# A change to a kernel

A Trainium2 kernel in Tile for eight cores. Each change is traced through the code before it is run; then its result is given, and at the end why.

## The inputs

From the reference program:

~~~python
D_MODEL = 1024
BATCH = 1
SEQ = 256
DEPTH = 2
CHUNK = 64
MIX_WIDTH = D_MODEL
N_MIXERS = 4
GROUP_WIDTH = MIX_WIDTH // N_MIXERS
POOL_WINDOWS = (2, 4, 8, 16)
POOL_GROUP = GROUP_WIDTH // len(POOL_WINDOWS)
SGU_HEADS = 4
SGU_BLOCK = 128
SGU_HEAD_DIM = GROUP_WIDTH // SGU_HEADS
LRU_BLOCKS = 4
LRU_BLOCK_DIM = GROUP_WIDTH // LRU_BLOCKS
CONV_WIDTH = 4
LRU_C = 8.0
HGRN_HEADS = 4
HGRN_HEAD_DIM = GROUP_WIDTH // HGRN_HEADS
N_IN_SLICES = 9
IN_WIDTH = N_IN_SLICES * GROUP_WIDTH
D_FF = 7 * D_MODEL // 2
N_EXPERTS = 8
TOP_K = 2
N_DENSE = (DEPTH + 1) // 2
N_MOE = DEPTH // 2
EPS = 1e-6
MIN_FORGET = 1e-30
kernel_name = 'hybrid_stream_block'
~~~

The reference program's inputs, by name, type and shape, before any split over the cores:

~~~text
x: bfloat16 [1, 256, 1024]
c: bfloat16 [1, 1024]
w_mod: bfloat16 [2, 1024, 6144]
b_mod: bfloat16 [2, 6144]
norm_mix: bfloat16 [2, 1024]
norm_ffn: bfloat16 [2, 1024]
norm_final: bfloat16 [1024]
w_in: bfloat16 [2, 1024, 2304]
w_out: bfloat16 [2, 1024, 1024]
pool_w: bfloat16 [2, 4, 64, 64]
pool_scale: bfloat16 [2, 256]
pool_out_norm: bfloat16 [2, 256]
sgu_ws: bfloat16 [2, 4, 128, 128]
sgu_b: bfloat16 [2, 4, 128]
sgu_out_norm: bfloat16 [2, 256]
conv_w: bfloat16 [2, 4, 256]
conv_b: bfloat16 [2, 256]
lru_wa: bfloat16 [2, 4, 64, 64]
lru_ba: bfloat16 [2, 256]
lru_wx: bfloat16 [2, 4, 64, 64]
lru_bx: bfloat16 [2, 256]
lru_lambda: bfloat16 [2, 256]
lru_out_norm: bfloat16 [2, 256]
hgrn_gamma: bfloat16 [2, 256]
hgrn_out_norm: bfloat16 [2, 256]
ffn_w1: bfloat16 [1, 1024, 3584]
ffn_w3: bfloat16 [1, 1024, 3584]
ffn_w2: bfloat16 [1, 3584, 1024]
router_w: bfloat16 [1, 1024, 8]
router_b: bfloat16 [1, 8]
moe_w1: bfloat16 [1, 8, 1024, 3584]
moe_w3: bfloat16 [1, 8, 1024, 3584]
moe_w2: bfloat16 [1, 8, 3584, 1024]
~~~

## The kernel

This version passes the check below. Lines that stand in the diff are not repeated here, as marked.

~~~python
import numpy as np
import ml_dtypes
# ... lines 3 to 8 stand in the diff
OP = mybir.AluOpType
G8 = [list(range(8))]
H4 = ("core_a", "core_b")
A8 = ("core_a", "core_b", "hbm")
EPS = 1e-6
def input_shard_spec():
    return {
        "w_mod": (None, None, A8),
        "b_mod": (None, A8),
        "w_out": (None, None, A8),
        "pool_w": (None, H4, None, None),
        "pool_scale": (None, H4),
        "sgu_ws": (None, H4, None, None),
        "sgu_b": (None, H4, None),
        "conv_w": (None, None, H4),
        "conv_b": (None, H4),
        "lru_wa": (None, H4, None, None),
        "lru_ba": (None, H4),
        "lru_wx": (None, H4, None, None),
        "lru_bx": (None, H4),
        "lru_lambda": (None, H4),
        "hgrn_gamma": (None, H4),
        "ffn_w1": (None, None, A8),
        "ffn_w3": (None, None, A8),
        "ffn_w2": (None, A8, None),
        "moe_w1": (None, A8, None, None),
        "moe_w3": (None, A8, None, None),
        "moe_w2": (None, A8, None, None),
    }
def _tables():
    bf = ml_dtypes.bfloat16
    ident = np.eye(128, dtype=np.float32)
    pool = np.zeros((4, 128, 2, 256), np.float32)
    for g, win in enumerate((2, 4, 8, 16)):
        for t in range(256):
            n = min(t + 1, win)
            for s in range(t - n + 1, t + 1):
                pool[g, s % 128, s // 128, t] += 1.0 / n
            pool[g, t % 128, t // 128, t] -= 1.0
    s = np.arange(32)[:, None]
    t = np.arange(32)[None, :]
    m6 = np.zeros((128, 6, 32), np.float32)
    lv = [(s == t)]
    for L in (1, 2, 4, 8, 16):
        lv.append((s // (2 * L) == t // (2 * L)) & (s % (2 * L) < L) & (t % (2 * L) >= L))
    for i, m in enumerate(lv):
        m6[:, i, :] = np.tile(m.astype(np.float32), (4, 1))
    s = np.arange(128)[:, None]
    t = np.arange(128)[None, :]
    m2 = np.zeros((128, 2, 128), np.float32)
    for i, L in enumerate((32, 64)):
        m2[:, i, :] = (s // (2 * L) == t // (2 * L)) & (s % (2 * L) < L) & (t % (2 * L) >= L)
    qm = np.zeros((128, 4, 32), np.float32)
    for p in range(128):
        qm[p, p // 32, :] = 1.0
    tri = (s <= t).astype(np.float32)
    blk = (s // 64 == t // 64).astype(np.float32) / 256.0
    sel = np.zeros((128, 128), np.float32)
# ... lines 67 to 74 stand in the diff
    nc = tc.nc
    V, S, PE, GP, SP = nc.vector, nc.scalar, nc.tensor, nc.gpsimd, nc.sync
    out = outs[0]
    cnp, pnp = _tables()
# ... lines 79 to 85 stand in the diff
            return pool.tile(shape, dt, name=name, tag=name, **kw)
        S.preload_act_table_set("exp_and_others")
        sp_pid = SP.partition_id()
        sp_h = SP.snap(sp_pid // 2)
        v_pid = V.partition_id()
        v_h = V.snap(v_pid // 2)
        v_j = V.snap(v_pid % 2)
        xt = t_("xt", [128, 2, 1024], BF, cst)
        SP.dma_start(out=xt[:], in_=ins["x"][0].rearrange("(b p) d -> p b d", p=128))
        cw = cnp.shape[1]
        con = t_("con", [128, cw], BF, cst)
        S.dma_start(out=con[:], in_=ctab[:, :])
        o = 0
        ident = con[:, 0:128]; o = 128
        m6 = con[:, o:o + 192].rearrange("p (l t) -> p l t", l=6); o += 192
        m2 = con[:, o:o + 256].rearrange("p (l t) -> p l t", l=2); o += 256
        qm = con[:, o:o + 128].rearrange("p (q t) -> p q t", q=4); o += 128
# ... lines 103 to 136 stand in the diff
        def small(name, shape, src, eng, dt=BF):
            tl = t_(name, shape, dt, cst)
            eng.dma_start(out=tl[:], in_=src, allow_slow_non_contiguous=True) if False else eng.dma_start(out=tl[:], in_=src)
            return tl
        bmod = small("bmod", [128, 2, 6], ins["b_mod"][:, :].rearrange("l (m p) -> p l m", p=128), S)
        nmix = small("nmix", [128, 2, 8], ins["norm_mix"][:, :].rearrange("l (k p) -> p l k", p=128), S)
        nffn = small("nffn", [128, 2, 8], ins["norm_ffn"][:, :].rearrange("l (k p) -> p l k", p=128), S)
        nfin = small("nfin", [128, 8], ins["norm_final"][:].rearrange("(k p) -> p k", p=128), S)
        pw = small("pw", [64, 2, 64], ins["pool_w"][:, 0].rearrange("l i j -> i l j"), GP)
        psc = small("psc", [64, 2], ins["pool_scale"][:, :].rearrange("l c -> c l"), GP)
        ws = small("ws", [128, 2, 128], ins["sgu_ws"][:, 0].rearrange("l t s -> t l s"), GP)
        sgb = small("sgb", [1, 2, 128], ins["sgu_b"][:, 0:1].rearrange("l o t -> o l t"), GP)
        gain = t_("gain", [128, 2, 8], BF, cst)
        for m, nme in enumerate(("pool_out_norm", "sgu_out_norm", "lru_out_norm", "hgrn_out_norm")):
            for l in range(2):
                GP.dma_start(out=gain[(m % 2) * 64:(m % 2) * 64 + 64, l, m // 2::2],
                             in_=ins[nme][l].rearrange("(h q) -> q h", q=64))
        cvw = t_("cvw", [64, 2, 4], BF, cst)
        for l in range(2):
            GP.dma_start(out=cvw[:, l, :], in_=ins["conv_w"][l].rearrange("k c -> c k"))
        cvb = t_("cvb", [128, 2], BF, cst)
        for hf in range(2):
            GP.dma_start(out=cvb[hf * 64:hf * 64 + 64, :], in_=ins["conv_b"][:, :].rearrange("l c -> c l"))
        wax = t_("wax", [64, 2, 128], BF, cst)
        GP.dma_start(out=wax[:, :, 0:64], in_=ins["lru_wa"][:, 0].rearrange("l i j -> i l j"))
        GP.dma_start(out=wax[:, :, 64:128], in_=ins["lru_wx"][:, 0].rearrange("l i j -> i l j"))
        bax = t_("bax", [128, 2], BF, cst)
        GP.dma_start(out=bax[0:64, :], in_=ins["lru_ba"][:, :].rearrange("l c -> c l"))
        GP.dma_start(out=bax[64:128, :], in_=ins["lru_bx"][:, :].rearrange("l c -> c l"))
        lam = small("lam", [64, 2], ins["lru_lambda"][:, :].rearrange("l c -> c l"), GP)
        gam = small("gam", [64, 2], ins["hgrn_gamma"][:, :].rearrange("l c -> c l"), GP)
        rw = small("rw", [128, 8, 8], ins["router_w"][0].rearrange("(k p) e -> p k e", p=128), GP)
# ... lines 169 to 183 stand in the diff
        V.memset(onesk[:], 1.0 / 1024)
        ones64 = t_("ones64", [128, 64], BF, cst)
        V.memset(ones64[:], 1.0 / 64)
        xpad = t_("xpad", [64, 259], BF, cst)
        V.memset(xpad[:, 0:3], 0.0)
        RS1 = t_("RS1", [128, 256], BF, cst)
        V.memset(RS1[64:128, :], 1.0)
        onef = t_("onef", [128, 256], F32, cst)
        V.memset(onef[:], 1.0)
        def rsq(dst, src, tmp):
            S.activation(tmp, src, AF.Ln, bias=EPS)
            S.activation(dst, tmp, AF.Exp, scale=-0.5)
        def sil2(dst, th, x):
            V.scalar_tensor_tensor(dst, th, 1.0, x, OP.add, OP.mult)
        lamf = t_("lamf", [64, 2], F32, cst)
        V.tensor_copy(lamf[:], lam[:])
        la = t_("la", [64, 2], F32, cst)
        V.scalar_tensor_tensor(la[:], lamf[:], -1.0, lamf[:], OP.mult, OP.min)
        S.activation(la[:], la[:], AF.Exp)
        S.activation(la[:], la[:], AF.Ln, bias=1.0)
        V.tensor_scalar(lamf[:], lamf[:], 0.0, None, OP.min)
        c2 = t_("c2", [64, 2], F32, cst)
        V.tensor_sub(c2[:], lamf[:], la[:])
        V.tensor_scalar(c2[:], c2[:], 4.0, None, OP.mult)
        c16 = t_("c16", [64, 2], F32, cst)
        V.tensor_scalar(c16[:], c2[:], 2.0, None, OP.mult)
        baxh = t_("baxh", [128, 2], F32, cst)
        V.tensor_scalar(baxh[:], bax[:], 0.5, None, OP.mult)
        cvbf = t_("cvbf", [128, 2], F32, cst)
        V.tensor_copy(cvbf[:], cvb[:])
        pscf = t_("pscf", [64, 2], F32, cst)
        V.tensor_copy(pscf[:], psc[:])
        lbt = t_("lbt", [64, 1], F32, cst)
        V.tensor_sub(lbt[:], gam[:, 1:2], gam[:, 0:1])
        S.activation(lbt[:], lbt[:], AF.Tanh, scale=0.5)
        hc = t_("hc", [128, 4], F32, cst)
        V.tensor_scalar(hc[64:128, 0:1], lbt[:], -0.25, 0.25, OP.mult, OP.add)
        V.tensor_scalar(hc[64:128, 1:2], lbt[:], 0.25, 0.75, OP.mult, OP.add)
        V.tensor_scalar(hc[64:128, 2:3], lbt[:], 0.125, -0.125, OP.mult, OP.add)
        V.tensor_scalar(hc[64:128, 3:4], lbt[:], -0.125, 0.125, OP.mult, OP.add)
        cvwf = t_("cvwf", [64, 2, 4], F32, cst)
        V.tensor_copy(cvwf[:], cvw[:])
        cdg = t_("cdg", [64, 2, 4, 128], BF, cst)
        for l in range(2):
            for k in range(4):
                V.tensor_scalar(cdg[:, l, k, :], dup[0:64, :], cvwf[:, l, k:k + 1], None, OP.mult)
        wsT = t_("wsT", [128, 2, 128], BF, cst)
        for l in range(2):
            p_ = pp.tile([128, 1024], BF, name="psb", tag="ps")
            PE.transpose(p_[:, 0:128], ws[:, l, :], ident)
            V.tensor_mul(wsT[:, l, :], p_[:, 0:128], tri)
        xall = t_("xall", [128, 8, 256], BF, wk)
        for q in range(2):
            p_ = pp.tile([128, 1024], BF, name="psb", tag="ps")
            for kk in range(4):
                for b in range(2):
                    k = q * 4 + kk
                    PE.transpose(p_[:, kk * 256 + b * 128: kk * 256 + (b + 1) * 128], xt[:, b, k * 128:(k + 1) * 128], ident)
            V.tensor_copy(xall[:, q * 4:(q + 1) * 4, :], p_[:].rearrange("p (k t) -> p k t", k=4))
        xown = t_("xown", [128, 256], F32, cst)
        V.tensor_copy(xown[:], xall[:, bass.ds(v_pid, 1), :].rearrange("p o t -> p (o t)"))
        cps = pp.tile([128, 1024], BF, name="psb", tag="ps")
        PE.transpose(cps[:, 0:8], c8[:], ident[0:8, 0:8])
        cth = t_("cth", [128, 8], F32, cst)
        S.activation(cth[:], cps[:, 0:8], AF.Tanh, scale=0.5)
        cact = t_("cact", [128, 8], BF, cst)
        sil2(cact[:], cth[:], cps[:, 0:8])
        def collective(dst, src, repeat=None, rearrange=None, reduce=None):
            kw = dict(repeat=repeat) if repeat else (dict(rearrange=rearrange) if rearrange else dict(reduce=reduce, op=OP.add))
            with tc.collective(replica_groups=G8, shared_outs=[dst], shared_ins=[src] if reduce else [], sems=1) as cc:
                (r,) = cc.sems
                n = cc.remote_dma_broadcast_einops(dst, src, remote_sem=r, **kw)
                cc.wait_inc(r, n, acquire=[dst], acquire_for_writing=[src] if reduce else [])
        def do_mod(l, w):
            mp = ps()
            for m in range(6):
                for k in range(8):
                    PE.matmul(mp[:, m:m + 1], w[:, k, m * 128:(m + 1) * 128], cact[:, k:k + 1], start=(k == 0), stop=(k == 7))
            mo = t_(f"mo{l}", [128, 6], F32, cst)
            V.scalar_tensor_tensor(mo[:], mp[:, 0:6], 0.5, bmod[:, l, :], OP.mult, OP.add)
            mc = t_(f"mc{l}", [128, 8, 6], F32, cst)
            collective(mc[:], mo[:], repeat="R p m -> S p R m")
            mcf = mc[:].rearrange("p r m -> p (r m)")
            gc = t_(f"gc{l}", [128, 2, 8], F32, cst)
            V.scalar_tensor_tensor(gc[:, 0, :], mcf[:, 8:16], 1.0, nmix[:, l, :], OP.add, OP.mult)
# ... lines 269 to 283 stand in the diff
            for k in range(8):
                PE.matmul(p_[:, 0:256], onesk[:], sq[:, k, :], start=(k == 0), stop=(k == 7))
            r = t_("rstd", [128, 256], BF)
            rl = t_("rl", [128, 256])
            rsq(r[:], p_[:, 0:256], rl[:])
            return r
        def norm_h(src, gcol, shcol):
            r = rms_bcast(src, "n")
            h = t_("h", [128, 8, 256], BF)
            xr = t_("xr", [128, 8, 256], BF)
            for k in range(8):
                V.tensor_mul(xr[:, k, :], src[:, k, :], r[:])
                if k % 2 == 0:
                    S.activation(h[:, k, :], xr[:, k, :], AF.Identity, bias=shcol[:, k:k + 1], scale=gcol[:, k:k + 1])
                else:
                    V.tensor_scalar(h[:, k, :], xr[:, k, :], gcol[:, k:k + 1], shcol[:, k:k + 1], OP.mult, OP.add)
            return h
        def share_x():
            xs = t_("xs", [128, 256], BF)
            V.tensor_copy(xs[:], xown[:])
# ... lines 304 to 314 stand in the diff
                p_ = ps()
                for k in range(8):
                    PE.matmul(p_[:, 0:256], wf[:, k, i * 128:(i + 1) * 128], h[:, k, :], start=(k == 0), stop=(k == 7))
                return p_
            psC = feat(2)
            psB = feat(1)
            psT = []
            for b in range(2):
                p_ = ps()
                for k in range(8):
                    PE.matmul(p_[:, 0:384], h[:, k, b * 128:(b + 1) * 128], wtk[:, k, :], start=(k == 0), stop=(k == 7))
                psT.append(p_)
            psA = feat(0)
            y2 = t_("y2", [128, 2, 256], BF)
            tok = t_("tok", [128, 2, 128], BF)
            for b in range(2):
                S.copy(tok[:, b, :], psT[b][:, 256:384])
            S.preload_act_table_set("gelu_apprx_tanh_and_others")
            thC = t_("thC", [128, 256])
            S.activation(thC[:], psC[:, 0:256], AF.Tanh, scale=0.5)
            S.copy(xpad[:, 3:259], psB[0:64, 0:256])
            thg = t_("thg", [128, 256])
            S.activation(thg[64:128, :], psB[64:128, 0:256], AF.Tanh, scale=0.5)
            uu = t_("uu", [128, 256])
            S.activation(uu[:], psA[:, 0:256], AF.Gelu_apprx_tanh)
            vf = t_("vf", [128, 2, 256])
            for b in range(2):
                S.activation(vf[:, b, :], psT[b][:, 0:256], AF.Gelu_apprx_tanh)
            psX = ps()
            for k in range(4):
                PE.matmul(psX[:, 0:256], cdg[:, l, k, :], xpad[:, k:k + 256], start=(k == 0), stop=(k == 3))
            xc2 = t_("xc2", [128, 256])
            S.activation(xc2[64:128, :], psX[64:128, 0:256], AF.Identity, bias=cvbf[64:128, l:l + 1])
            xcb = t_("xcb", [64, 256], BF)
            V.tensor_scalar(xcb[:], psX[0:64, 0:256], cvbf[0:64, l:l + 1], None, OP.add)
            psG = ps()
            PE.matmul(psG[:, 0:256], wax[:, l, :], xcb[:], start=True, stop=True)
            thG = t_("thG", [128, 256])
            S.activation(thG[:], psG[:, 0:256], AF.Tanh, scale=0.5, bias=baxh[:, l:l + 1])
            S.preload_act_table_set("natural_log_exp_and_others")
            q2 = t_("q2", [64, 256])
            sil2(q2[:], thC[0:64, :], psC[0:64, 0:256])
            Fc = t_("Fc", [64, 256])
            kk = t_("kk", [64, 256])
            if l == 0:
                V.tensor_scalar(kk[:], thC[64:128, :], -0.25, 0.25, OP.mult, OP.add)
                V.tensor_scalar(Fc[:], thC[64:128, :], 0.5, 0.5, OP.mult, OP.add)
            else:
                V.tensor_scalar(Fc[:], thC[64:128, :], hc[64:128, 0:1], hc[64:128, 1:2], OP.mult, OP.add)
                V.tensor_scalar(kk[:], thC[64:128, :], hc[64:128, 2:3], hc[64:128, 3:4], OP.mult, OP.add)
            V.tensor_scalar(Fc[:], Fc[:], 1e-30, None, OP.max)
            Bc = t_("Bc", [64, 256])
# ... lines 367 to 374 stand in the diff
                for b in range(2):
                    for qd in range(4):
                        c0 = b * 128 + qd * 32
                        PE.matmul(pS[qd * 32:qd * 32 + 32, idx, b, :], lh[:, c0:c0 + 32], rh[:, c0:c0 + 32], start=True, stop=True)
            diag(0, kb, qb)
            ps2 = ps()
            p2 = ps2[:].rearrange("p (l b t) -> p l b t", l=2, b=2)
            ps3 = ps()
            L = 1
            idx = 1
            while L <= 128:
                QK = wk.tile([64, 256], BF, name="QK", tag="QK", bufs=3)
                def vw(tl):
                    return tl[:].rearrange("p (n s l) -> p n s l", s=2, l=L)
                nb = 128 // L
                V.tensor_mul(vw(QK)[:, :, 0, :], vw(kk)[:, :, 0, :], vw(Bc)[:, :, 0, :])
                V.tensor_mul(vw(QK)[:, :, 1, :], vw(q2)[:, :, 1, :], vw(Fc)[:, :, 1, :])
                if L < 128:
                    V.tensor_mul(vw(Bc)[:, :, 0, :], vw(Bc)[:, :, 0, :], vw(Fc)[:, :, 1, L - 1:L].to_broadcast([64, nb, L]))
                    V.tensor_mul(vw(Fc)[:, :, 1, :], vw(Fc)[:, :, 1, :], vw(Fc)[:, :, 0, L - 1:L].to_broadcast([64, nb, L]))
                if L <= 16:
                    diag(idx, QK, QK)
                elif L <= 64:
                    for b in range(2):
                        PE.matmul(p2[:, 0 if L == 32 else 1, b, :], QK[:, b * 128:(b + 1) * 128], QK[:, b * 128:(b + 1) * 128], start=True, stop=True)
                else:
                    PE.matmul(ps3[:, 0:128], QK[:, 0:128], QK[:, 128:256], start=True, stop=True)
                idx += 1
                L *= 2
            sm = t_("sm", [128, 6, 2, 32])
            V.tensor_mul(sm[:], pS, m6.unsqueeze(2).to_broadcast([128, 6, 2, 32]))
            sr = t_("sr", [128, 2, 32])
            V.tensor_reduce(sr[:], sm[:].rearrange("p l b t -> p b t l"), mybir.AxisListType.X, OP.add)
            Sd = t_("Sd", [128, 2, 4, 32], BF)
            for b in range(2):
# ... lines 410 to 415 stand in the diff
            for b in range(2):
                oo = psO[64:128, b * 128:(b + 1) * 128]
                vt = tok[:, b, 64:128]
                PE.matmul(oo, vt, s2[:, 0, b, :], start=True, stop=False)
                PE.matmul(oo, vt, s2[:, 1, b, :], start=False, stop=False)
                if b == 1:
                    PE.matmul(oo, tok[:, 0, 64:128], s3[:], start=False, stop=False)
                PE.matmul(oo, vt, Sd[:, b].rearrange("p q t -> p (q t)"), start=False, stop=True)
            sqo = t_("sqo", [128, 256], BF)
            S.activation(sqo[64:128, :], psO[64:128, 0:256], AF.Square)
            psN = ps()
            PE.matmul(psN[64:128, 0:256], ones64[64:128, :], sqo[64:128, :], start=True, stop=True)
            rso = t_("rso", [128, 256])
            rsq(rso[64:128, :], psN[64:128, 0:256], rso[64:128, :])
            sg = t_("sg", [128, 256])
# ... lines 431 to 470 stand in the diff
            collective(yg[:], ysd[:], repeat="R p t -> S p R t")
            sq = t_("sq", [128, 8, 256], BF)
            for r in range(8):
                if r % 2 == 0:
                    V.tensor_mul(sq[:, r, :], yg[:, r, :], yg[:, r, :])
                else:
                    S.activation(sq[:, r, :], yg[:, r, :], AF.Square)
            RS0 = t_("RS0", [128, 256], BF)
            for j in range(2):
                p_ = ps()
                for hh_ in range(4):
                    PE.matmul(p_[:, 0:256], blk, sq[:, 2 * hh_ + j, :], start=(hh_ == 0), stop=(hh_ == 3))
                if j == 0:
                    rl = t_("rl", [128, 256])
                    rsq(RS0[:], p_[:, 0:256], rl[:])
                else:
                    rl = t_("rl2", [64, 256])
                    rsq(RS1[0:64, :], p_[0:64, 0:256], rl[:])
            ys = t_("xr", [128, 8, 256], BF)
            psY = ps()
            for r in range(8):
                V.tensor_mul(ys[:, r, :], yg[:, r, :], (RS0 if r % 2 == 0 else RS1)[:])
                PE.matmul(psY[:, 0:256], wos[:, r, :], ys[:, r, :], start=(r == 0), stop=(r == 7))
            V.scalar_tensor_tensor(xown[:], psY[:, 0:256], go[:, 0:1], xown[:], OP.mult, OP.add)
            return share_x()
        def reduce_add(part, go):
            fo = t_("fo", [128, 256], BF)
# ... lines 498 to 509 stand in the diff
            for k in range(8):
                PE.matmul(p1[0:112, 0:256], f1[:, k, f * 112:(f + 1) * 112], h[:, k, :], start=(k == 0), stop=(k == 7))
            for k in range(8):
                PE.matmul(p3[0:112, 0:256], f3[:, k, f * 112:(f + 1) * 112], h[:, k, :], start=(k == 0), stop=(k == 7))
            s_ = wk.tile([128, 256], BF, name="sil", tag="sil", bufs=2)
            S.activation(s_[0:112, :], p1[0:112, 0:256], AF.Silu)
            V.tensor_mul(hid[:, f, :], p3[0:112, 0:256], s_[0:112, :])
        part = t_("yg", [128, 8, 256], BF)
        for d in range(8):
            p_ = ps()
            for f in range(4):
# ... lines 521 to 532 stand in the diff
            for k in range(8):
                PE.matmul(pl[:, 0:8], h[:, k, b * 128:(b + 1) * 128], rw[:, k, :], start=False, stop=(k == 7))
            lg = wk.tile([128, 8], F32, name="lg", tag="lg", bufs=2)
            V.tensor_copy(lg[:], pl[:, 0:8])
            mx = wk.tile([128, 8], F32, name="mx", tag="mx", bufs=2)
            V.max(mx[:], lg[:])
            lo = wk.tile([128, 4], F32, name="lo", tag="lo", bufs=2)
            V.tensor_copy(lo[:, 0:1], lg[:, bass.ds(v_pid, 1)])
            V.tensor_add(lo[:, 1:2], mx[:, 0:1], mx[:, 1:2])
# ... lines 542 to 581 stand in the diff
        nff = t_("nff", [128, 8], F32, cst)
        V.tensor_copy(nff[:], nfin[:])
        fin = t_("h", [128, 8, 256], BF)
        for k in range(8):
            V.scalar_tensor_tensor(fin[:, k, :], xa[:, k, :], nff[:, k:k + 1], r[:], OP.mult, OP.mult)
        ot = wk.tile([128, 2, 1024], BF, name="ot", tag="yg")
        for b in range(2):
            p_ = pp.tile([128, 1024], BF, name="psb", tag="ps")
            for k in range(8):
                PE.transpose(p_[:, k * 128:(k + 1) * 128], fin[:, k, b * 128:(b + 1) * 128], ident)
            (V.tensor_copy if b else S.copy)(ot[:, b, :], p_[:])
            SP.dma_start(out=out[0, b * 128:(b + 1) * 128, :], in_=ot[:, b, :])
~~~

## The check

Each version is built for the chip and then run in the instruction-level simulator with its race detector on. The run must end, and the outputs must be finite and agree with the reference within bounds. A version can fail by a data race, a semaphore race, a deadlock, NaN or inf, wrong values, a read of memory that it has not written, or a refusal by the build. The simulator fills memory that was never written with NaN and refuses most reads of bytes that still belong to an earlier tile. Tile gives a tile its slot at its first write; tiles of one tag take their slots in the order in which the code first writes them, while other ready work may be reordered; a deadlock over slots is found when the kernel is built.

## Change 1, to the kernel above

~~~diff
--- before.py
+++ after.py
@@ -3,6 +3,7 @@
 import concourse.bass as bass
 import concourse.tile as tile
 from concourse import mybir
+from concourse.dve_ops import TENSOR_MUL_SAT
 BF = mybir.dt.bfloat16
 F32 = mybir.dt.float32
 AF = mybir.ActivationFunctionType
@@ -67,8 +68,9 @@
     sel[np.arange(128), np.arange(128)] = 1.0
     dup = np.concatenate([np.eye(64), np.eye(64)], 1)
     dup = np.concatenate([dup, dup], 0)
+    iot = np.tile(np.arange(1, 257, dtype=np.float32)[None, :], (128, 1))
     consts = np.concatenate(
-        [ident, m6.reshape(128, -1), m2.reshape(128, -1), qm.reshape(128, -1), tri, blk, dup], axis=1
+        [ident, m6.reshape(128, -1), m2.reshape(128, -1), qm.reshape(128, -1), tri, blk, dup, iot], axis=1
     )
     return consts.astype(bf), pool.astype(bf)
 def kernel(tc, ins, outs):
@@ -79,7 +81,8 @@
     ctab = nc.inline_tensor(cnp, name="ctab")
     ptab = nc.inline_tensor(pnp, name="ptab")
     with tc.sbuf_pool(name="cst", bufs=1) as cst, tc.sbuf_pool(name="wk", bufs=1) as wk, \
-            tc.sbuf_pool(name="wt", bufs=1) as wp, tc.psum_pool(name="ps", bufs=8) as pp:
+            tc.sbuf_pool(name="wt", bufs=1) as wp, tc.psum_pool(name="ps", bufs=8) as pp, \
+            tc.manual_schedule(engines={mybir.EngineType.Activation}):
         def ps(p=128, n=256, dt=F32, name="ps"):
             return pp.tile([128, 512], F32, name=name, tag="ps")
         def t_(name, shape, dt=F32, pool=wk, **kw):
@@ -103,34 +106,43 @@
         tri = con[:, o:o + 128]; o += 128
         blk = con[:, o:o + 128]; o += 128
         dup = con[:, o:o + 128]; o += 128
+        iot = con[:, o:o + 256]; o += 256
         def wtile(name, shape, tag, bufs=1):
             return wp.tile(shape, BF, name=name, tag=tag, bufs=bufs)
-        wmod = []
+        gate = [None]
+        NB = 11
+        def ld(out_, in_):
+            d = SP.dma_start(out=out_, in_=in_)
+            if gate[0] is not None:
+                tc.add_manual_dep(d.ins, gate[0].ins.name,
+                                  mybir.DependencyInfo(mybir.DependencyClass.Sync, mybir.DependencyReason.DATA),
+                                  reason="pace the weight loads")
+            return d
         def load_mod(l):
             w = wtile(f"wm{l}", [128, 8, 768], "wm")
             v = ins["w_mod"][l].rearrange("(k p) n -> p k n", p=128)
             for q in range(2):
-                SP.dma_start(out=w[:, :, q * 384:(q + 1) * 384], in_=v[:, :, q * 384:(q + 1) * 384])
+                ld(w[:, :, q * 384:(q + 1) * 384], v[:, :, q * 384:(q + 1) * 384])
             return w
         c8 = t_("c8", [8, 128], BF, cst)
         S.dma_start(out=c8[:], in_=ins["c"][0].rearrange("(k p) -> k p", p=128))
         wm0 = load_mod(0)
         FS = {"pg": 4, "pu": 1, "px": 3, "dg": 8, "dq": 5, "dfz": 6}
         def load_win(l):
-            wf = wtile(f"wf{l}", [128, 8, 384], "wf", 2)
-            wtk = wtile(f"wtk{l}", [128, 8, 384], "wtk", 2)
+            wf = wtile(f"wf{l}", [128, 8, 384], "wf", 1)
+            wtk = wtile(f"wtk{l}", [128, 8, 384], "wtk", 1)
             v = ins["w_in"][l].rearrange("(k p) n -> p k n", p=128)
             for i, nme in ((4, "dq"), (5, "dfz"), (2, "px"), (3, "dg"), (0, "pg"), (1, "pu")):
-                SP.dma_start(out=wf[:, :, i * 64:(i + 1) * 64], in_=v[:, :, bass.ds(FS[nme] * 256 + sp_h * 64, 64)])
-            SP.dma_start(out=wtk[:, :, 0:256], in_=v[:, :, 512:768])
-            SP.dma_start(out=wtk[:, :, 256:320], in_=v[:, :, bass.ds(sp_h * 64, 64)])
-            SP.dma_start(out=wtk[:, :, 320:384], in_=v[:, :, bass.ds(7 * 256 + sp_h * 64, 64)])
+                ld(wf[:, :, i * 64:(i + 1) * 64], v[:, :, bass.ds(FS[nme] * 256 + sp_h * 64, 64)])
+            ld(wtk[:, :, 0:256], v[:, :, 512:768])
+            ld(wtk[:, :, 256:320], v[:, :, bass.ds(sp_h * 64, 64)])
+            ld(wtk[:, :, 320:384], v[:, :, bass.ds(7 * 256 + sp_h * 64, 64)])
             return wf, wtk
         def load_wout(l):
-            w = wtile(f"wo{l}", [128, 8, 128], "wo", 2)
+            w = wtile(f"wo{l}", [128, 8, 128], "wo", 1)
             v = ins["w_out"][l].rearrange("(m h q) n -> m q h n", m=4, q=64)
             for m in range(4):
-                SP.dma_start(out=w[(m % 2) * 64:(m % 2) * 64 + 64, m // 2::2, :], in_=v[m])
+                ld(w[(m % 2) * 64:(m % 2) * 64 + 64, m // 2::2, :], v[m])
             return w
         win0 = load_win(0)
         wo0 = load_wout(0)
@@ -169,15 +181,6 @@
         rb = small("rb", [1, 8], ins["router_b"][:, :], GP)
         pm = t_("pm", [128, 2, 256], BF, cst)
         SP.dma_start(out=pm[:], in_=ptab[bass.ds(sp_h, 1)].rearrange("o p b t -> p (o b) t"))
-        wm1 = load_mod(1)
-        f1 = wtile("f1", [128, 8, 448], "mw", 9)
-        f3 = wtile("f3", [128, 8, 448], "mw", 9)
-        f2 = wtile("f2", [112, 4, 1024], "mw", 9)
-        SP.dma_start(out=f1[:], in_=ins["ffn_w1"][0].rearrange("(k p) n -> p k n", p=128))
-        SP.dma_start(out=f3[:], in_=ins["ffn_w3"][0].rearrange("(k p) n -> p k n", p=128))
-        SP.dma_start(out=f2[:], in_=ins["ffn_w2"][0].rearrange("(f p) n -> p f n", p=112))
-        win1 = load_win(1)
-        wo1 = load_wout(1)
         ones = t_("ones", [128, 128], BF, cst)
         V.memset(ones[:], 1.0)
         onesk = t_("onesk", [128, 128], BF, cst)
@@ -269,15 +272,17 @@
             V.scalar_tensor_tensor(gc[:, 1, :], mcf[:, 32:40], 1.0, nffn[:, l, :], OP.add, OP.mult)
             go = t_(f"go{l}", [128, 2], F32, cst)
             V.tensor_copy(go[:, 0:1], mcf[:, bass.ds(v_pid + 16, 1)])
-            V.tensor_copy(go[:, 1:2], mcf[:, bass.ds(v_pid + 40, 1)])
-            return mcf, gc, go
+            gi = V.tensor_copy(go[:, 1:2], mcf[:, bass.ds(v_pid + 40, 1)])
+            return mcf, gc, go, gi
         mod = [None, None]
         mod[0] = do_mod(0, wm0)
         def rms_bcast(src, name):
             sq = t_("sq", [128, 8, 256], BF)
             for k in range(8):
                 if k % 2 == 0:
-                    V.tensor_mul(sq[:, k, :], src[:, k, :], src[:, k, :])
+                    i_ = V.tensor_mul(sq[:, k, :], src[:, k, :], src[:, k, :])
+                    if k == 0:
+                        gate[0] = i_
                 else:
                     S.activation(sq[:, k, :], src[:, k, :], AF.Square)
             p_ = ps()
@@ -304,11 +309,14 @@
             xa = t_("xall", [128, 8, 256], BF)
             collective(xa[:], xs[:], repeat="R p t -> S p R t")
             return xa
+        hook = [None]
         def mixers(l, xa, win, wo):
             wf, wtk = win
-            mcf, gc, go = mod[l]
+            mcf, gc, go, _ = mod[l]
             S.preload_act_table_set("natural_log_exp_and_others")
             h = norm_h(xa, gc[:, 0, :], mcf[:, 0:8])
+            if hook[0] is not None:
+                hook[0]()
             wos = t_("wos", [128, 8, 128], BF)
             V.tensor_mul(wos[:], wo[:], gain[:, l, :].unsqueeze(2).to_broadcast([128, 8, 128]))
             def feat(i):
@@ -367,8 +375,8 @@
             GP.memset(Bc[:], 1.0)
             qb = t_("qb", [64, 256], BF)
             kb = t_("kb", [64, 256], BF)
-            S.copy(qb[:], q2[:])
-            S.copy(kb[:], kk[:])
+            V.tensor_copy(qb[:], q2[:])
+            V.tensor_copy(kb[:], kk[:])
             psS = ps()
             pS = psS[:, 0:384].rearrange("p (l b t) -> p l b t", l=6, b=2)
             def diag(idx, lh, rh):
@@ -410,6 +418,40 @@
                 V.tensor_mul(Sd[:, b], qm, sr[:, b, :].unsqueeze(1).to_broadcast([128, 4, 32]))
             s2 = t_("s2", [128, 2, 2, 128], BF)
             V.tensor_mul(s2[:], p2, m2.unsqueeze(2).to_broadcast([128, 2, 2, 128]))
+            aa = t_("aa", [64, 256])
+            S.activation(aa[:], thG[0:64, :], AF.Exp, scale=c2[:, l:l + 1], bias=c2[:, l:l + 1])
+            st = t_("st", [64, 256])
+            S.activation(st[:], thG[0:64, :], AF.Exp, scale=c16[:, l:l + 1], bias=c16[:, l:l + 1])
+            V.tensor_scalar(st[:], st[:], 1.0, 1.0, OP.min, OP.subtract)
+            S.activation(st[:], st[:], AF.Ln, scale=-0.25, bias=1e-37)
+            S.activation(st[:], st[:], AF.Exp, scale=0.5)
+            gx = t_("gx", [64, 256])
+            sil2(gx[:], thG[64:128, :], xc2[64:128, :])
+            V.tensor_mul(gx[:], gx[:], st[:])
+            hh = t_("hh", [64, 256])
+            V.tensor_tensor_scan(hh[:], aa[:], gx[:], 0.0, OP.mult, OP.add)
+            V.tensor_mul(y2[0:64, 1, :], uu[0:64, :], hh[:])
+            vn = t_("vn", [128, 2, 64], BF)
+            psZ = ps()
+            for b in range(2):
+                bs = wk.tile([128, 6], F32, name="bs", tag="bs", bufs=2)
+                V.bn_stats(bs[:], vf[:, b, :])
+                mv = wk.tile([128, 2], F32, name="mv", tag="mv", bufs=2)
+                V.bn_aggr(mv[:], bs[:])
+                rsq(mv[:, 1:2], mv[:, 1:2], mv[:, 1:2])
+                V.tensor_scalar(vn[:, b, :], vf[:, b, bass.ds(v_h * 64, 64)], mv[:, 0:1], mv[:, 1:2], OP.subtract, OP.mult)
+                zz = psZ[64:128, b * 128:(b + 1) * 128]
+                PE.matmul(zz, ones[0:1, 0:64], sgb[:, l, :], start=True, stop=False)
+                PE.matmul(zz, vn[:, b, :], wsT[:, l, :], start=False, stop=True)
+            V.tensor_mul(y2[64:128, 0, :], uu[64:128, :], psZ[64:128, 0:256])
+            psD = ps()
+            for b in range(2):
+                PE.matmul(psD[0:64, 0:256], tok[:, b, 0:64], pm[:, b, :], start=(b == 0), stop=(b == 1))
+            dT = t_("dT", [64, 256], BF)
+            S.copy(dT[:], psD[0:64, 0:256])
+            psP = ps()
+            PE.matmul(psP[0:64, 0:256], pw[:, l, :], dT[:], start=True, stop=True)
+            S.activation(y2[0:64, 0, :], psP[0:64, 0:256], AF.Identity, scale=pscf[:, l:l + 1])
             s3 = t_("s3", [128, 128], BF)
             S.copy(s3[:], ps3[:, 0:128])
             psO = ps()
@@ -431,40 +473,6 @@
             sil2(sg[64:128, :], thg[64:128, :], psB[64:128, 0:256])
             V.tensor_mul(sg[64:128, :], sg[64:128, :], rso[64:128, :])
             V.scalar_tensor_tensor(y2[64:128, 1, :], psO[64:128, 0:256], 0.5, sg[64:128, :], OP.mult, OP.mult)
-            aa = t_("aa", [64, 256])
-            S.activation(aa[:], thG[0:64, :], AF.Exp, scale=c2[:, l:l + 1], bias=c2[:, l:l + 1])
-            st = t_("st", [64, 256])
-            S.activation(st[:], thG[0:64, :], AF.Exp, scale=c16[:, l:l + 1], bias=c16[:, l:l + 1])
-            V.tensor_scalar(st[:], st[:], 1.0, 1.0, OP.min, OP.subtract)
-            S.activation(st[:], st[:], AF.Ln, scale=-0.25, bias=1e-37)
-            S.activation(st[:], st[:], AF.Exp, scale=0.5)
-            gx = t_("gx", [64, 256])
-            sil2(gx[:], thG[64:128, :], xc2[64:128, :])
-            V.tensor_mul(gx[:], gx[:], st[:])
-            hh = t_("hh", [64, 256])
-            V.tensor_tensor_scan(hh[:], aa[:], gx[:], 0.0, OP.mult, OP.add)
-            V.tensor_mul(y2[0:64, 1, :], uu[0:64, :], hh[:])
-            vn = t_("vn", [128, 2, 64], BF)
-            psZ = ps()
-            for b in range(2):
-                bs = wk.tile([128, 6], F32, name="bs", tag="bs", bufs=2)
-                V.bn_stats(bs[:], vf[:, b, :])
-                mv = wk.tile([128, 2], F32, name="mv", tag="mv", bufs=2)
-                V.bn_aggr(mv[:], bs[:])
-                rsq(mv[:, 1:2], mv[:, 1:2], mv[:, 1:2])
-                V.tensor_scalar(vn[:, b, :], vf[:, b, bass.ds(v_h * 64, 64)], mv[:, 0:1], mv[:, 1:2], OP.subtract, OP.mult)
-                zz = psZ[64:128, b * 128:(b + 1) * 128]
-                PE.matmul(zz, ones[0:1, 0:64], sgb[:, l, :], start=True, stop=False)
-                PE.matmul(zz, vn[:, b, :], wsT[:, l, :], start=False, stop=True)
-            V.tensor_mul(y2[64:128, 0, :], uu[64:128, :], psZ[64:128, 0:256])
-            psD = ps()
-            for b in range(2):
-                PE.matmul(psD[0:64, 0:256], tok[:, b, 0:64], pm[:, b, :], start=(b == 0), stop=(b == 1))
-            dT = t_("dT", [64, 256], BF)
-            S.copy(dT[:], psD[0:64, 0:256])
-            psP = ps()
-            PE.matmul(psP[0:64, 0:256], pw[:, l, :], dT[:], start=True, stop=True)
-            S.activation(y2[0:64, 0, :], psP[0:64, 0:256], AF.Identity, scale=pscf[:, l:l + 1])
             ysd = t_("ysd", [128, 256], BF)
             V.tensor_copy(ysd[:], y2[:, bass.ds(v_j, 1), :].rearrange("p o t -> p (o t)"))
             yg = t_("yg", [128, 8, 256], BF)
@@ -498,12 +506,35 @@
             collective(fo[:], part[:], reduce="R p S t -> S p t")
             V.scalar_tensor_tensor(xown[:], fo[:], go[:, 1:2], xown[:], OP.mult, OP.add)
             return share_x()
+        gate[0] = mod[0][3]
+        f1 = wtile("f1", [128, 8, 448], "mw", NB)
+        f3 = wtile("f3", [128, 8, 448], "mw", NB)
+        f2 = wtile("f2", [112, 4, 1024], "mw", NB)
+        ld(f1[:], ins["ffn_w1"][0].rearrange("(k p) n -> p k n", p=128))
+        ld(f3[:], ins["ffn_w3"][0].rearrange("(k p) n -> p k n", p=128))
+        ld(f2[:], ins["ffn_w2"][0].rearrange("(f p) n -> p f n", p=112))
+        wm1 = load_mod(1)
         xa = mixers(0, xall, win0, wo0)
-        mod[1] = do_mod(1, wm1)
-        mcf, gc, go = mod[0]
+        mcf, gc, go, _ = mod[0]
         S.preload_act_table_set("natural_log_exp_and_others")
         h = norm_h(xa, gc[:, 1, :], mcf[:, 24:32])
         S.preload_act_table_set("silu_and_others")
+        win1 = load_win(1)
+        wo1 = load_wout(1)
+        moe = []
+        def load_moe():
+            i = len(moe)
+            if i < 14:
+                w = wp.tile([128, 8, 512], BF, name=f"mw{i}", tag="mw", bufs=NB)
+                q = i // 2
+                ld(w[:], ins["moe_w1" if i % 2 == 0 else "moe_w3"][0, 0].rearrange("(k p) n -> p k n", p=128)[:, :, q * 512:(q + 1) * 512])
+            else:
+                w = wp.tile([128, 14, 256], BF, name=f"mw{i}", tag="mw", bufs=NB)
+                q, fh = (i - 14) // 2, (i - 14) % 2
+                ld(w[:], ins["moe_w2"][0, 0].rearrange("(f p) n -> p f n", p=128)[:, fh * 14:(fh + 1) * 14, q * 256:(q + 1) * 256])
+            moe.append(w)
+        load_moe()
+        mod[1] = do_mod(1, wm1)
         hid = t_("hid0", [112, 4, 256], BF)
         for f in range(4):
             p1, p3 = ps(), ps()
@@ -521,12 +552,14 @@
                 PE.matmul(p_[:, 0:256], f2[:, f, d * 128:(d + 1) * 128], hid[:, f, :], start=(f == 0), stop=(f == 3))
             (V.tensor_copy if d % 2 else S.copy)(part[:, d, :], p_[:, 0:256])
         xa = reduce_add(part, go)
+        hook[0] = lambda: [load_moe() for _ in range(6)]
         xa = mixers(1, xa, win1, wo1)
-        mcf, gc, go = mod[1]
+        mcf, gc, go, _ = mod[1]
         S.preload_act_table_set("natural_log_exp_and_others")
         h = norm_h(xa, gc[:, 1, :], mcf[:, 24:32])
         S.preload_act_table_set("silu_and_others")
-        cmb = t_("cmb", [128, 2], BF)
+        cmb = t_("cmb", [128, 2], F32)
+        mk = t_("mk", [128, 2], BF)
         for b in range(2):
             pl = ps()
             PE.matmul(pl[:, 0:8], ones[0:1, :], rb[:], start=True, stop=False)
@@ -542,40 +575,91 @@
             V.scalar_tensor_tensor(lo[:, 2:3], lo[:, 0:1], 2.0, lo[:, 1:2], OP.mult, OP.subtract)
             S.activation(lo[:, 2:3], lo[:, 2:3], AF.Tanh, scale=0.5)
             V.tensor_scalar(lo[:, 2:3], lo[:, 2:3], 0.5, 0.5, OP.mult, OP.add)
-            V.scalar_tensor_tensor(cmb[:, b:b + 1], lo[:, 0:1], mx[:, 1:2], lo[:, 2:3], OP.is_ge, OP.mult)
-        cb = t_("cb", [128, 256], BF)
-        pcb = ps()
+            V.tensor_copy(cmb[:, b:b + 1], lo[:, 2:3])
+            V.tensor_tensor(mk[:, b:b + 1], lo[:, 0:1], mx[:, 1:2], OP.is_ge)
+        for _ in range(22 - len(moe)):
+            load_moe()
+        I32 = mybir.dt.int32
+        pr = ps()
+        PE.matmul(pr[:, 0:1], tri, mk[:, 0:1], start=True, stop=True)
+        PE.matmul(pr[:, 1:2], tri, mk[:, 1:2], start=True, stop=False)
+        PE.matmul(pr[:, 1:2], ones[:], mk[:, 0:1], start=False, stop=True)
+        PE.matmul(pr[0:1, 2:3], ones[:, 0:1], mk[:, 0:1], start=True, stop=False)
+        PE.matmul(pr[0:1, 2:3], ones[:, 0:1], mk[:, 1:2], start=False, stop=True)
+        cnt = t_("cnt", [1, 1], I32, cst)
+        V.tensor_scalar(cnt[:], pr[0:1, 2:3], 1.0, None, OP.max)
+        n_pe = PE.value_load(cnt[0:1, 0:1], min_val=1, max_val=256)
+        n_s = S.value_load(cnt[0:1, 0:1], min_val=1, max_val=256)
+        n_v = V.value_load(cnt[0:1, 0:1], min_val=1, max_val=256)
+        rpe, rs_, rv = PE.shape_register(0), S.shape_register(0), V.shape_register(0)
+        PE.move_shape([rpe], [[(1, n_pe)]])
+        S.move_shape([rs_], [[(1, n_s)]])
+        V.move_shape([rv], [[(1, n_v)]])
+        rk = t_("rk", [128, 2], F32, cst)
+        V.tensor_mul(rk[:], pr[:, 0:2], mk[:])
+        Pm = t_("Pm", [128, 2, 256], BF)
+        Pw = t_("Pw", [128, 2, 256], BF)
         for b in range(2):
-            PE.matmul(pcb[:, b * 128:(b + 1) * 128], cmb[:, b:b + 1].to_broadcast([128, 128]), ident, start=True, stop=True)
-        V.tensor_copy(cb[:], pcb[:, 0:256])
+            V.tensor_scalar(Pm[:, b, :], iot, rk[:, b:b + 1], None, OP.is_equal)
+            V.tensor_scalar(Pw[:, b, :], Pm[:, b, :], cmb[:, b:b + 1], None, OP.mult)
+        htok = wk.tile([128, 2, 1024], BF, name="htok", tag="sq")
+        for b in range(2):
+            p_ = pp.tile([128, 1024], BF, name="psb", tag="ps")
+            for k in range(8):
+                PE.transpose(p_[:, k * 128:(k + 1) * 128], h[:, k, b * 128:(b + 1) * 128], ident)
+            (V.tensor_copy if b else S.copy)(htok[:, b, :], p_[:])
+        hg = wk.tile([128, 8, 256], BF, name="hg", tag="xall")
+        for kp in range(4):
+            p_ = ps()
+            for kk_ in range(2):
+                k = kp * 2 + kk_
+                for b in range(2):
+                    PE.matmul(p_[:, kk_ * 256:kk_ * 256 + 256], htok[:, b, k * 128:(k + 1) * 128], Pm[:, b, :], start=(b == 0), stop=(b == 1))
+            (V.tensor_copy if kp % 2 else S.copy)(hg[:, 2 * kp:2 * kp + 2, :], p_[:].rearrange("p (k t) -> p k t", k=2))
+        Cm = t_("Cm", [128, 2, 256], BF)
+        p_ = pp.tile([128, 1024], BF, name="psb", tag="ps")
+        for hf in range(2):
+            for b in range(2):
+                PE.transpose(p_[:, hf * 256 + b * 128:hf * 256 + (b + 1) * 128], Pw[:, b, hf * 128:(hf + 1) * 128], ident)
+        V.tensor_copy(Cm[:], p_[:, 0:512].rearrange("p (h t) -> p h t", h=2))
+        yf = wk.tile([128, 8, 256], BF, name="yf", tag="xr")
+        GP.memset(yf[:], 0.0)
         hid = t_("hid1", [128, 28, 256], BF)
-        NB = 9
         for q in range(7):
-            w1 = wp.tile([128, 8, 512], BF, name="mw", tag="mw", bufs=NB)
-            w3 = wp.tile([128, 8, 512], BF, name="mw", tag="mw", bufs=NB)
-            SP.dma_start(out=w1[:], in_=ins["moe_w1"][0, 0].rearrange("(k p) n -> p k n", p=128)[:, :, q * 512:(q + 1) * 512])
-            SP.dma_start(out=w3[:], in_=ins["moe_w3"][0, 0].rearrange("(k p) n -> p k n", p=128)[:, :, q * 512:(q + 1) * 512])
+            w1, w3 = moe[2 * q], moe[2 * q + 1]
             for ff in range(4):
                 p1, p3 = ps(), ps()
                 for k in range(8):
-                    PE.matmul(p1[:, 0:256], w1[:, k, ff * 128:(ff + 1) * 128], h[:, k, :], start=(k == 0), stop=(k == 7))
+                    PE.matmul(p1[:, 0:256].shape_from_register(rpe), w1[:, k, ff * 128:(ff + 1) * 128], hg[:, k, :].shape_from_register(rpe), start=(k == 0), stop=(k == 7))
                 for k in range(8):
-                    PE.matmul(p3[:, 0:256], w3[:, k, ff * 128:(ff + 1) * 128], h[:, k, :], start=(k == 0), stop=(k == 7))
+                    PE.matmul(p3[:, 0:256].shape_from_register(rpe), w3[:, k, ff * 128:(ff + 1) * 128], hg[:, k, :].shape_from_register(rpe), start=(k == 0), stop=(k == 7))
                 s_ = wk.tile([128, 256], BF, name="sil", tag="sil", bufs=2)
-                S.activation(s_[:], p1[:, 0:256], AF.Silu)
-                V.tensor_mul(s_[:], s_[:], cb[:])
-                V.tensor_mul(hid[:, q * 4 + ff, :], p3[:, 0:256], s_[:])
-        part = t_("yg", [128, 8, 256], BF)
-        w2 = []
-        for q in range(7):
-            w = wp.tile([128, 4, 1024], BF, name="mw", tag="mw", bufs=NB)
-            SP.dma_start(out=w[:], in_=ins["moe_w2"][0, 0].rearrange("(f p) n -> p f n", p=128)[:, q * 4:(q + 1) * 4, :])
-            w2.append(w)
+                S.activation(s_[:].shape_from_register(rs_), p1[:, 0:256].shape_from_register(rs_), AF.Silu)
+                V.custom_op(TENSOR_MUL_SAT, out=hid[:, q * 4 + ff, :].shape_from_register(rv), in0=p3[:, 0:256].shape_from_register(rv),
+                            in1=s_[:].shape_from_register(rv), s0=3.0e38, s1=-3.0e38)
         for d in range(8):
             p_ = ps()
             for f in range(28):
-                PE.matmul(p_[:, 0:256], w2[f // 4][:, f % 4, d * 128:(d + 1) * 128], hid[:, f, :], start=(f == 0), stop=(f == 27))
-            (V.tensor_copy if d % 2 else S.copy)(part[:, d, :], p_[:, 0:256])
+                w = moe[14 + (d // 2) * 2 + f // 14]
+                PE.matmul(p_[:, 0:256].shape_from_register(rpe), w[:, f % 14, (d % 2) * 128:(d % 2) * 128 + 128], hid[:, f, :].shape_from_register(rpe), start=(f == 0), stop=(f == 27))
+            if d % 2:
+                V.tensor_copy(yf[:, d, :].shape_from_register(rv), p_[:, 0:256].shape_from_register(rv))
+            else:
+                S.activation(yf[:, d, :].shape_from_register(rs_), p_[:, 0:256].shape_from_register(rs_), AF.Copy)
+        yt = wk.tile([128, 2, 1024], BF, name="yt", tag="sq")
+        for hf in range(2):
+            p_ = pp.tile([128, 1024], BF, name="psb", tag="ps")
+            for d in range(8):
+                PE.transpose(p_[:, d * 128:(d + 1) * 128], yf[:, d, hf * 128:(hf + 1) * 128], ident)
+            (V.tensor_copy if hf else S.copy)(yt[:, hf, :], p_[:])
+        part = t_("yg", [128, 8, 256], BF)
+        for dp in range(4):
+            p_ = ps()
+            for dd in range(2):
+                d = dp * 2 + dd
+                for hf in range(2):
+                    PE.matmul(p_[:, dd * 256:dd * 256 + 256], yt[:, hf, d * 128:(d + 1) * 128], Cm[:, hf, :], start=(hf == 0), stop=(hf == 1))
+            (V.tensor_copy if dp % 2 else S.copy)(part[:, 2 * dp:2 * dp + 2, :], p_[:].rearrange("p (k t) -> p k t", k=2))
         xa = reduce_add(part, go)
         S.preload_act_table_set("natural_log_exp_and_others")
         r = rms_bcast(xa, "f")
~~~

### Trace

1. The hunks in order:
   - Import of `TENSOR_MUL_SAT`.
   - `iot` (256 bf16 columns) joins the constants.
   - `manual_schedule` covers Activation.
   - `ld` gates weight DMAs. `wf`, `wtk` and `wo` drop to one buffer, and `mw` rises from 9 to 11.
   - The early `wm1`, `f1..f2`, `win1` and `wo1` loads move later.
   - `do_mod` returns `gi`, and `rms_bcast` resets `gate[0]`.
   - `mixers` gains a hook, `qb`/`kb` move to Vector, and the LRU, SGU and pool block moves ahead of `s3`/`psO`.
   - `do_mod(1)` moves after the FFN norm.
   - The MoE gathers its tokens through `Pm`, runs over a register-held count, and scatters back through `Cm`. Tags touched include sq, xall, xr, yg, ps, mw.

2. Constants. `iot` is 1..256, and bf16 holds every integer to 256 exactly. `con` takes its width from `cnp.shape[1]`: 1088+256 = 1344. The order in `concatenate` (`dup, iot`) matches the offsets, so `iot` is con[:, 1088:1344].

3. Gates. Can a gated load wait for something that needs it? `f1`, `f3`, `f2` and `wm1` wait on `gi`, the last copy in `do_mod(0)`; that needs only `wm0`, loaded while `gate[0]` is None. `wm1` uses the single wm slot after `do_mod(0)` has read `wm0`. `win1`/`wo1` wait on the FFN norm's first square and on the release of the layer-0 tiles by `mixers(0)`. Every edge points to an earlier instruction, so no cycle appears here.

4. The mw ring. Write order is f1, f3, f2, mw0..mw21: 25 tiles in 11 slots. One load before the FFN and six in the hook make ten tiles. The closing loop adds 22-7 = 15. mw7 takes slot eleven. mw8..mw10 need f1, f3 and f2 released, and the layer-0 FFN has done that.

   mw11 needs mw0 free, although its DMA is written before the loop that reads mw0. Does that close a cycle? The q=0 readers need `hg` and the PE shape register, both of which come from `h`, `mk` and `cnt`; none comes from a later SP load. Middle trip: q=3 reads mw6 and mw7, freeing mw17 and mw18. Last: mw21 needs mw10, read at q=5, while the w2 loop needs mw14..21. Releases follow reads, and only SP stalls meanwhile.

5. PSUM tags with Activation in program order. In `mixers` the order is psC, psB, psT0, psT1, psA, psX, psG, psS (eight), then ps2, ps3, psZ, psD, psP, psO, psN. psB lives to `sg`, and ps3 now lives across the moved block. Does the pool run out? By psZ, the readers of psC, psT, psA, psX and psG all precede it in the text. At psO, at most psB, ps3, psZ, psD, psP and psO are live. The Activation stream never needs a result written later in the text.

6. The moved block. It reads `thG`, `xc2`, `uu`, `vf`, `tok`, `pm`, `c2` and `c16`, all written earlier. It writes y2[0:64, 1], y2[64:128, 0] and y2[0:64, 0]; the HGRN tail writes y2[64:128, 1]. All four quarters precede `ysd`. Exp and Ln still follow the natural_log_exp preload.

7. Space, in bytes per partition with 32-byte padding.
   - cst: 17792 in the printed tiles (xt 4096, con 2688, cdg 2048, others).
   - wk: five 4096 tiles, hid1 14336, hid0 2048, Pm+Pw+Cm 3072 and the rest, 74880.
   - wt: 12288+6144+6144+2048+11·8192 = 116736.

   The sum is 209408. The Trainium skill's SBUF page gives about 208 KiB usable, 212992. Some 3.5 KB remains, so it fits on the printed lines, though closely.

8. Counting. `pr[:,0:1]` takes tri against mk0, an inclusive rank. `pr[:,1:2]` adds the whole mk0 count, and `pr[0:1,2:3]` is the total. Three groups share a bank, and by the skill's PSUM page a `start` clears the bank's bits. Could a later start fall inside an open group? Each group is closed in text before the next starts. Finished groups lose only bits, not data. The two-matmul groups would be harmed only if PE instructions on one bank were reordered; dependencies kept per bank, with queue order between TensorE instructions, rule that out.

   `cnt` is a Vector write to SBUF of max(total, 1), at most 256, inside the `value_load` bounds.

9. Masks. `rk` = rank·mk is 0 for unselected tokens, and `iot` starts at 1, so their rows of `Pm` are zero. Selected ranks 1..n hit slots 0..n-1. With zero tokens n becomes 1, slot 0 of `hg` is zeros, and `Cm` is zero: the result is finite and correct.

10. Gather shapes. Transposing h block k, b gives [t, d] into htok columns k·128. `hg` = htok.T@Pm gives [d, slot], with one-hot copies exact in bf16. All 256 columns are written, so the register-limited reads are covered.

11. Partial tiles. `s_`, `hid` and p1/p3 are written only in columns 0..n-1. Who reads further? Silu, the custom op and the w2 matmuls each carry a shape register loaded from the same `cnt`: `rpe`, `rs_`, `rv`. Nothing reads `hid` at full width. `yf` is read at full width by the transposes, but `GP.memset(yf[:], 0.0)` covers it first, in SBUF, where GpSimd may write. No NaN column arises.

12. Custom op. in0 is in PSUM, in1 in SBUF: one PSUM tensor input, which the skill's PSUM page allows. The bounds ±3e38 lie outside the data. The order of s0 and s1 is defined in a module not printed, so no fault is assumed.

13. Scatter. `yt` ([slot, d]) takes the sq slot after `htok`'s last read by `hg`. `Cm` comes from `Pw` blocks at columns hf·256+b·128, giving [slot, hf, t]. `part` = Σ yt.T·Cm gives [d, t] with both halves accumulated. The router weight is bf16, as the old `cb` was. `hg` takes xall after the norm has read xa; `yf` takes xr after `h` is built.

14. Collectives. `do_mod(1)` moves to the same place on every core. Token counts differ per core but change only operand lengths, not the instruction sequence or any semaphore count.

15. Weighing. No step reached a failure. The riskiest access is the full-width read of `yf` after writes of n columns, closed by `GP.memset(yf[:], 0.0)`. Residual risks are the narrow space margin and the unprinted custom-op and shape-register rules. The forecast is a pass.

Verdict before the run: it passes the check (chance of passing: 77 in 100).

### Result

The version passed the check.

## Why change 1 passed

A near version read memory that it had not written, or went out of bounds:

~~~text
concourse.bass_interp.WorkerFailure: Worker process crashed during simulation: 1 (exit code 1), 2 (exit code 1), 3 (exit code 1), 4 (exit code 1), 5 (exit code 1), 6 (exit code 1), 7 (exit code 1), 8 (exit code 1)
Worker 1 raised RuntimeError: Attempt to read data for psum tensor ps_1559 (id: 74) accessed memory that's potentially conflicting with
- ps_1039 (line 86, id: 47)
- ps_1225 (line 86, id: 55)
~~~

From that version to this one:

~~~diff
--- before.py
+++ after.py
@@ -4,4 +4,5 @@
 import concourse.tile as tile
 from concourse import mybir
+from concourse.dve_ops import TENSOR_MUL_SAT
 BF = mybir.dt.bfloat16
 F32 = mybir.dt.float32
@@ -634,6 +635,7 @@
                     PE.matmul(p3[:, 0:256].shape_from_register(rpe), w3[:, k, ff * 128:(ff + 1) * 128], hg[:, k, :].shape_from_register(rpe), start=(k == 0), stop=(k == 7))
                 s_ = wk.tile([128, 256], BF, name="sil", tag="sil", bufs=2)
-                S.activation(s_[:], p1[:, 0:256], AF.Silu)
-                V.tensor_mul(hid[:, q * 4 + ff, :], p3[:, 0:256], s_[:])
+                S.activation(s_[:].shape_from_register(rs_), p1[:, 0:256].shape_from_register(rs_), AF.Silu)
+                V.custom_op(TENSOR_MUL_SAT, out=hid[:, q * 4 + ff, :].shape_from_register(rv), in0=p3[:, 0:256].shape_from_register(rv),
+                            in1=s_[:].shape_from_register(rv), s0=3.0e38, s1=-3.0e38)
         for d in range(8):
             p_ = ps()
~~~

The expert loop's matmuls write only the first n columns of each PSUM tile, because their outputs carry `.shape_from_register(rpe)`. The easiest place to break was any reader of those tiles that covers all 256 columns.

In the near version two readers did. `S.activation(s_[:], p1[:, 0:256], AF.Silu)` and `V.tensor_mul(hid[:, q * 4 + ff, :], p3[:, 0:256], s_[:])` read columns n to 255, which the current tile's matmuls had not written. Those bytes still belonged to earlier tiles of tag `ps`. The message says this: a read of `ps_1559` touched memory conflicting with `ps_1039` and `ps_1225`. It does not say which reader was stopped; the Silu is likely, as the first full-width read. The rule comes from the message and the check: the simulator refuses most reads of bytes that still belong to an earlier tile.

The passing version puts `rs_` on the Silu's input and output, and `rv` on all three tensors of `V.custom_op(TENSOR_MUL_SAT, ...)`. Both registers are loaded from the same `cnt` as `rpe`, so write and read widths agree. The later copies into `yf` read PSUM with `rs_` or `rv`, and `GP.memset(yf[:], 0.0)` covers the full-width transposes.

On a chip. No chip run of this version is shown, and a pass in the simulator leaves that open.

The trace in hindsight. The forecast was right, and step 11 decided it: it asks who reads past column n and names `rpe`, `rs_`, `rv` and one `cnt`. It names the p1/p3 readers too, so it reaches the lines that the near version lacked, though step 15 ranks the `yf` read as riskiest. Step 1's buffer counts agree with the diff. Step 3 is too narrow in "that needs only `wm0`": `gi` copies from `mcf`, which the collective in `do_mod(0)` fills from all eight cores' `mo`, so it also waits for the peers, though for no gated load. Step 7's totals can be recounted from the printed lines and the diff, and they are right: 17792 for cst, 74880 for wk and 116736 for wt, 209408 in all. The pass settles the space margin and the build's acceptance of the custom op and shape registers, which step 15 named as residual risks.

To carry over. When a change limits matmul outputs by a shape register, check that every reader of those PSUM tiles carries a register loaded from the same count, or that a full-width write comes first.
